# A change to a kernel

A Trainium2 kernel in Tile for eight cores. Each change is traced through the code before it is run; then its result is given, and at the end why.

## The inputs

From the reference program:

~~~python
D_MODEL = 2048
BATCH = 1
SEQ = 256
DEPTH = 2
HEAD_DIM = 128
N_HEADS = D_MODEL // HEAD_DIM
D_MIX = N_HEADS * HEAD_DIM
FOX_HEADS = N_HEADS // 2
NSA_HEADS = N_HEADS - FOX_HEADS
NSA_KV_HEADS = 2
NSA_GROUP = NSA_HEADS // NSA_KV_HEADS
CMP_BLOCK = 32
CMP_STRIDE = 16
SEL_BLOCK = 64
SEL_TOPK = 16
WINDOW = 512
Q_BLOCK = 128
SEL_Q_CHUNK = 16
D_FF = 5632
CONV_WIDTH = 3
ROPE_THETA = 10000.0
FORGET_BIAS_INIT = 3.0
FORCE_BONUS = 1000.0
NEG_INF = -1e30
TINY = 1e-30
EPS = 1e-6
D_IN = 3 * FOX_HEADS * HEAD_DIM + FOX_HEADS + NSA_HEADS * HEAD_DIM + 6 * NSA_KV_HEADS * HEAD_DIM + 3 * NSA_HEADS
kernel_name = "hymba_fox_nsa_convffn_adaln"
_drawn_inputs = setup_float32
def setup_float32(seed: int = 0) -> dict:
    key = jax.random.key(0)
    ks = jax.random.split(key, 20)
    f32 = jnp.float32
    nrm = lambda k, shape, sc: jax.random.normal(k, shape, f32) * sc
    L, D, HD = DEPTH, D_MODEL, HEAD_DIM
    return {
        "x": nrm(ks[0], (BATCH, SEQ, D), 1.0),
        "c": nrm(ks[1], (BATCH, D), 1.0),
        "attn_norm_g": 1.0 + nrm(ks[2], (L, D), 0.01),
        "ffn_norm_g": 1.0 + nrm(ks[3], (L, D), 0.01),
        "w_ada": nrm(ks[4], (L, D, 6 * D), 0.5 * D ** -0.5),
        "b_ada": nrm(ks[5], (L, 6 * D), 0.01),
        "w_in": nrm(ks[6], (L, D, D_IN), D ** -0.5),
        "b_fgate": FORGET_BIAS_INIT + nrm(ks[7], (L, FOX_HEADS), 0.5),
        "cmp_pos_k": nrm(ks[8], (L, CMP_BLOCK, HD), 0.02),
        "cmp_pos_v": nrm(ks[9], (L, CMP_BLOCK, HD), 0.02),
        "w_cmp1_k": nrm(ks[10], (L, CMP_BLOCK * HD, HD), (CMP_BLOCK * HD) ** -0.5),
        "w_cmp2_k": nrm(ks[11], (L, HD, HD), HD ** -0.5),
        "w_cmp1_v": nrm(ks[12], (L, CMP_BLOCK * HD, HD), (CMP_BLOCK * HD) ** -0.5),
        "w_cmp2_v": nrm(ks[13], (L, HD, HD), HD ** -0.5),
        "w_out": nrm(ks[14], (L, D_MIX, D), D_MIX ** -0.5),
        "w_up": nrm(ks[15], (L, D, 2 * D_FF), D ** -0.5),
        "conv_w": nrm(ks[16], (L, CONV_WIDTH, 2 * D_FF), CONV_WIDTH ** -0.5),
        "conv_b": nrm(ks[17], (L, 2 * D_FF), 0.01),
        "w_down": nrm(ks[18], (L, D_FF, D), D_FF ** -0.5),
        "final_norm_g": 1.0 + nrm(ks[19], (D,), 0.01),
    }
def setup_float32(seed=0):
    import zlib
    import numpy as np
    out = dict(_drawn_inputs(seed))
    spreads = {}
    factors = {'attn_norm_g': 8.0,
     'ffn_norm_g': 8.0,
     'b_ada': 3.967,
     'cmp_pos_k': 8.0,
     'cmp_pos_v': 30.48,
     'conv_b': 8.0,
     'final_norm_g': 34.213}
    for name, (base, spread) in spreads.items():
        noise = np.random.default_rng([zlib.crc32(name.encode()), seed]).standard_normal(out[name].shape)
        drawn = base * np.exp(spread * noise) if base else spread * noise
        out[name] = __import__('jax').numpy.asarray(drawn.astype(out[name].dtype))
    for name, factor in factors.items():
        out[name] = (out[name] * factor).astype(out[name].dtype)
    return out
def setup_inputs():
    return {k: jnp.asarray(v).astype(jnp.bfloat16) for k, v in setup_float32(0).items()}
~~~

## The kernel

This version passes the check below. Parts that the changes do not touch are left out, as marked.

~~~python
import math
import numpy as np
import ml_dtypes
import concourse.bass as bass
import concourse.tile as tile
from concourse import mybir
BF = mybir.dt.bfloat16
F32 = mybir.dt.float32
HF = mybir.dt.float16
ACT = mybir.ActivationFunctionType
ALU = mybir.AluOpType
AX = mybir.AxisListType
GROUPS = [list(range(8))]
DEPTH = 2
ET = mybir.EngineType
MANUAL = {ET.PE, ET.SP, ET.DVE, ET.Activation}
ADA_SLOT = {(0, 0): 0, (0, 1): 1, (0, 3): 0, (0, 2): 1, (0, 4): 2, (0, 5): 0, (1, 0): 1, (1, 1): 2, (1, 3): 0, (1, 2): 1, (1, 4): 2, (1, 5): 0}
EPS = 1e-6
TINY = 1e-30
KV0 = 4104
NG0 = 5640
FF0 = 3072
NQ0 = 3080
LNEXP = "natural_log_exp_and_others"
CORES = ("core_a", "core_b", "hbm")
# ... lines 26 to 45 left out
    rope = np.concatenate([c2, s2], 1)
    ident = np.concatenate([np.ones((128, 256)), np.zeros((128, 256))], 1)
    ropek = np.stack([rope, ident]).astype(np.float32)
# ... lines 49 to 61 left out
def kernel(tc, ins, outs):
    nc = tc.nc
    PE, DVE, SC, POOL, SP = nc.tensor, nc.vector, nc.scalar, nc.gpsimd, nc.sync
# ... lines 65 to 68 left out
    SC.preload_act_table_set(LNEXP)
    r = SP.partition_id()
    rv = DVE.partition_id()
    gv = DVE.snap(rv // 4)
    from contextlib import ExitStack
    with ExitStack() as st:
        cp = st.enter_context(tc.tile_pool(name="const", bufs=1))
        wp = st.enter_context(tc.tile_pool(name="wts", bufs=1))
        kp = st.enter_context(tc.tile_pool(name="work", bufs=1))
        k2 = st.enter_context(tc.tile_pool(name="work2", bufs=2))
        gp = st.enter_context(tc.tile_pool(name="gath", bufs=1))
        pp = st.enter_context(tc.tile_pool(name="psum", bufs=8, space=bass.MemoryType.PSUM))
        st.enter_context(tc.manual_schedule(engines=MANUAL))
        def psum(shape, dt=F32):
            return pp.tile(shape, dt, name="ps", tag="ps")
        def dma(out, in_, eng=None):
            (eng or SP).dma_start(out=out, in_=in_)
        rs_ = SC.partition_id()
        raw = cp.tile([48, 128], BF, name="raw")
        cvr = cp.tile([88, 128], BF, name="cvr")
        raw2 = cp.tile([18, 128], BF, name="raw2")
        cb = cp.tile([128, 416], BF, name="cb")
        xtok = k2.tile([128, 2, 256], BF, name="xtok", tag="rt1")
        bfg = cp.tile([128, 2], BF, name="bfg")
        R_C, R_BA, R_AN, R_FN, R_GF, R_PK, R_PV = 0, 16, 40, 44, 0, 2, 10
        dma(xtok[:], ins["x"][0].rearrange("(t p) f -> p t f", p=128))
        dma(cb[:], cb_d[:, :])
        dma(raw[R_C:R_C + 16, :], ins["c"][0, :].rearrange("(k p) -> k p", p=128), SC)
        for l in range(DEPTH):
            dma(raw[R_BA + 12 * l:R_BA + 12 * l + 12, :],
                ins["b_ada"][l].rearrange("(m q) -> m q", m=6)[:, bass.ds(256 * rs_, 256)].rearrange("m (j p) -> m j p", p=128), SC)
        dma(raw[R_AN:R_AN + 4, :], ins["attn_norm_g"].rearrange("l (j p) -> (l j) p", p=128), SC)
        dma(raw[R_FN:R_FN + 4, :], ins["ffn_norm_g"].rearrange("l (j p) -> (l j) p", p=128))
        ident = cb[:, 0:128]
        mask = cb[:, 128:256]
        cmask = cb[:, 256:286]
        vmask = cp.tile([128, 2], F32, name="vmask")
        def small_loads():
            yield dma(bfg[:], ins["b_fgate"].rearrange("l o -> (l o)").unsqueeze(0).partition_broadcast(128).rearrange("q a b -> q (a b)"))
            yield dma(raw2[R_PK:R_PK + 8, :], ins["cmp_pos_k"].rearrange("l a p -> (l a) p"))
            yield dma(raw2[R_PV:R_PV + 8, :], ins["cmp_pos_v"].rearrange("l a p -> (l a) p"))
            yield dma(raw2[R_GF:R_GF + 2, :], ins["final_norm_g"].rearrange("(j p) -> j p", p=128))
            for l in range(DEPTH):
                o = 44 * l
                w3 = ins["conv_w"][l].rearrange("j (b q) -> j b q", b=2)
                b3 = ins["conv_b"][l].rearrange("(b q) -> b q", b=2)
                for b in range(2):
                    yield dma(cvr[o + 15 * b:o + 15 * b + 15, :], w3[:, b, bass.ds(704 * r, 640)].rearrange("j (t p) -> j t p", p=128))
                    yield dma(cvr[o + 40:o + 43, 64 * b:64 * b + 64], w3[:, b, bass.ds(704 * r + 640, 64)])
                    yield dma(cvr[o + 43:o + 44, 64 * b:64 * b + 64], b3[b:b + 1, bass.ds(704 * r + 640, 64)])
                yield dma(cvr[o + 30:o + 40, :], b3[:, bass.ds(704 * r, 640)].rearrange("b (t p) -> b t p", p=128))
        small = small_loads()
        def load_ada(l, m, n=8):
            w = wp.tile([128, 16, 256], BF, name=f"wada{m}", tag=f"wada{ADA_SLOT[l, m]}")
            off = m * 2048 + 256 * r
            s = 16 // n
            for q in range(n):
                if (l, m) == (0, 3):
                    next(small, None)
                dma(w[:, s * q:s * q + s, :], ins["w_ada"][l, q * 128 * s:(q + 1) * 128 * s, bass.ds(off, 256)].rearrange("(k p) f -> p k f", p=128))
            return w
        def load_win(l, n8=8):
            src = ins["w_in"][l]
            un = (r + 2 * (r // 2)) % 10
            w = {}
            def piece(name, pieces):
                tot = sum(n for _, n in pieces)
                t = wp.tile([128, 16, tot], BF, name=f"w_{name}", tag=f"w_{name}")
                o = 0
                for off, n in pieces:
                    cnt = n8 if n == 128 else max(n8 // 2, 1) if n == 64 else 2 if n8 > 2 else 1
                    for q in range(cnt):
                        k0, k1 = 16 // cnt * q, 16 // cnt * (q + 1)
                        next(small, None)
                        dma(t[:, k0:k1, o:o + n], src[k0 * 128:k1 * 128, bass.ds(off, n)].rearrange("(k p) f -> p k f", p=128))
                    o += n
                w[name] = t
# ... lines 146 to 148 left out
            if l == 0:
                dma(ropeq[:], cf_d[:, :])
            w1 = wp.tile([128, 2, 4, 128], BF, name="w1", tag="w1")
            w2 = wp.tile([128, 2, 128], BF, name="w2", tag="w2")
            for i, s in enumerate(("k", "v")):
                dma(w1[:, i], ins[f"w_cmp1_{s}"][l].rearrange("(a p) e -> p a e", p=128))
                dma(w2[:, i], ins[f"w_cmp2_{s}"][l])
            w["w1"], w["w2"] = w1, w2
            piece("fk", [(1024 + 128 * r, 128)])
            piece("fq", [(128 * r, 128)])
            return w
        def load_out(l):
            w = wp.tile([128, 16, 256], BF, name="wout", tag="wout")
            for q in range(8):
                next(small, None)
                dma(w[:, 2 * q:2 * q + 2, :], ins["w_out"][l, q * 256:(q + 1) * 256].rearrange("(k p) f -> p k f", p=128))
            return w
        def load_up_gate(l):
            w = wp.tile([128, 16, 768], BF, name="wug", tag="wug")
            src = ins["w_up"][l].rearrange("(k p) f -> p k f", p=128)
            for k in range(16):
                if k % 4 == 0:
                    dma(w[:, k:k + 4, 704:768], src[:, k:k + 4, bass.ds(5632 + 640 + 704 * r, 64)])
                dma(w[:, k, 0:704], src[:, k, bass.ds(704 * r, 704)])
            return w
        def load_up_val(l):
            w = wp.tile([128, 16, 640], BF, name="wuv", tag="wuv")
            src = ins["w_up"][l].rearrange("(k p) f -> p k f", p=128)
            for k in range(16):
                dma(w[:, k, :], src[:, k, bass.ds(5632 + 704 * r, 640)])
            return w
        def load_down(l):
            w = wp.tile([128, 5, 2048], BF, name="wdn", tag="wdn")
            wt = wp.tile([64, 2048], BF, name="wdnt", tag="wdnt")
            src = ins["w_down"][l]
            dma(wt[:], src[640:704, :])
            for i in range(5):
                for a, n in ((0, 704), (704, 704), (1408, 640)):
                    dma(w[:, i, a:a + n], src[128 * i:128 * i + 128, a:a + n])
            return w, wt
        wada = {}
        wada[0] = [load_ada(0, 0, 2), load_ada(0, 1, 2)]
        ropek = cp.tile([128, 512], F32, name="ropek")
        dma(ropek[:], ropek_d[bass.ds((r + 2) // 8, 1)].rearrange("o p f -> (o p) f"))
        ropeq = cp.tile([128, 512], F32, name="ropeq")
        win = {0: load_win(0, 2)}
# ... lines 195 to 201 left out
        wuv = {0: load_up_val(0)}
        wada[0][5] = load_ada(0, 5)
        wdn = {0: load_down(0)}
        epst = cp.tile([128, 1], F32, name="epst")
        DVE.memset(epst[:], EPS)
        ones_b = cp.tile([128, 128], BF, name="ones_b")
        DVE.memset(ones_b[:], 1.0)
        ones_f = cp.tile([128, 128], F32, name="ones_f")
        DVE.memset(ones_f[:], 1.0)
        DVE.tensor_copy(vmask[:], cb[:, 286:288])
        nth = cp.tile([128, 256], HF, name="nth")
        DVE.tensor_copy(nth[:, 0:128], cb[:, 288:416])
        DVE.memset(nth[:, 128:256], -1.0)
        identh = cp.tile([128, 128], HF, name="identh")
        DVE.tensor_copy(identh[:], ident)
        xT = k2.tile([128, 2, 256], F32, name="xT", tag="xT")
        pst = psum([128, 4, 128], BF)
        for t in range(2):
            for j in range(2):
                PE.transpose(pst[:, 2 * j + t, :], xtok[:, t, j * 128:(j + 1) * 128], ident)
        DVE.tensor_copy(xT[:].rearrange("p j f -> p (j f)"), pst[:].rearrange("p a f -> p (a f)"))
        class Round:
            def __init__(self, stream, outs, sems=None):
                self.outs = outs
                self.ctx = tc.collective(replica_groups=GROUPS, shared_outs=outs, sems=sems or len(outs), stream=stream)
                self.cc = self.ctx.__enter__()
            def send(self, i, in_ap, pattern="R p f -> S p R f", form="repeat"):
                out, sem = self.outs[i], self.cc.sems[i]
                inc = self.cc.remote_dma_broadcast_einops(out, in_ap, remote_sem=sem, **{form: pattern})
                self.cc.wait_inc(sem, inc, acquire=[out])
            def close(self):
                self.ctx.__exit__(None, None, None)
        prev = {}
        def norm_round(stream, width=258, sems=None, before=()):
            H = [gp.tile([128, 8, width], HF, name=f"H{j}", tag=f"H{j}") for j in range(2)]
            sg = gp.tile([8, 256], F32, name="sg", tag="sg")
            return H, sg, Round(stream, [H[0][:], H[1][:], sg[:], *before], sems)
        def send_ssq(xT, rnd):
            sq = kp.tile([128, 2, 256], BF, name="sq", tag="Vn")
            ps = psum([128, 256])
            for j in range(2):
                SC.activation(sq[:, j, :], xT[:, j, :], ACT.Square)
                PE.matmul(ps[:], lhsT=ones_b[:], rhs=sq[:, j, :], start=(j == 0), stop=(j == 1))
            row = gp.tile([1, 256], F32, name="row", tag="row")
            SC.copy(row[:], ps[0:1, :])
            rnd.send(2, row[:], "R p f -> S (R p) f")
        def stats(sg, last=False):
            ps = psum([128, 258])
            if not last:
                PE.matmul(ps[:, 0:256], lhsT=ones_f[0:8, :], rhs=sg[:], start=True, stop=True)
            for t in range(2):
                PE.matmul(ps[:, 256 + t:257 + t], lhsT=sg[:, t * 128:(t + 1) * 128], rhs=ones_f[0:8, 0:1], start=True, stop=True)
            c = slice(256, 258) if last else slice(0, 258)
            ms = kp.tile([128, 258], F32, name="ms", tag="Kn")
            SC.activation(ms[:, c], ps[:, c], ACT.Ln, scale=1.0 / 2048.0, bias=epst[:])
            rs = kp.tile([128, 258], F32, name="rs", tag="rs")
            SC.activation(rs[:, c], ms[:, c], ACT.Exp, scale=-0.5)
            rf = None
            if prev:
                rf = kp.tile([128, 258], F32, name="rf", tag="rf")
                DVE.tensor_tensor(rf[:, c], rs[:, c], prev["sd"][:, c], op=ALU.mult)
            if not last:
                sd = kp.tile([128, 258], F32, name="sd", tag="sd")
                SC.activation(sd[:], ms[:], ACT.Exp, scale=0.5)
                prev["rs"], prev["sd"] = rs, sd
            return rf
        first = norm_round("na", sems=16)
# ... lines 269 to 271 left out
        par = cp.tile([128, 48], F32, name="par")
        DVE.tensor_copy(par[:], psr[:])
        c_raw = par[:, R_C:R_C + 16]
        par2 = cp.tile([128, 18], F32, name="par2")
        gfin = par2[:, 0:2]
        cwf = cp.tile([128, DEPTH, 4, 11], F32, name="cwf")
        cws = cp.tile([128, DEPTH, 11], F32, name="cws")
# ... lines 279 to 287 left out
        ce = cp.tile([128, 16], F32, name="ce")
# ... lines 289 to 292 left out
        cact = cp.tile([128, 16], HF, name="cact")
        DVE.tensor_tensor(cact[:], ce[:], c_raw, op=ALU.mult)
        def conv_params():
            psc = psum([128, 88], BF)
            PE.transpose(psc[:], cvr[:], ident[0:88, 0:88])
            for l in range(DEPTH):
                o = 44 * l
                DVE.tensor_copy(cwf[:, l, 0:3, 0:5], psc[:, o:o + 15].rearrange("p (j t) -> p j t", j=3))
                DVE.tensor_copy(cwf[:, l, 0:3, 6:11], psc[:, o + 15:o + 30].rearrange("p (j t) -> p j t", j=3))
                DVE.tensor_copy(cwf[:, l, 3, 0:5], psc[:, o + 30:o + 35])
                DVE.tensor_copy(cwf[:, l, 3, 6:11], psc[:, o + 35:o + 40])
                DVE.tensor_copy(cwf[:, l, :, 5], psc[:, o + 40:o + 44])
                DVE.tensor_tensor(cws[:, l, :], cwf[:, l, 0, :], cwf[:, l, 1, :], op=ALU.add)
                DVE.tensor_tensor(cws[:, l, :], cws[:, l, :], cwf[:, l, 2, :], op=ALU.add)
        mods = {l: cp.tile([128, 6, 2], F32, name=f"mods{l}") for l in range(DEPTH)}
        def ada(l, ms):
            ps = psum([128, 2 * len(ms)])
            for i, m in enumerate(ms):
                for j in range(2):
                    for k in range(16):
                        PE.matmul(ps[:, 2 * i + j:2 * i + j + 1], lhsT=wada[l][m][:, k, j * 128:(j + 1) * 128], rhs=cact[:, k:k + 1], start=(k == 0), stop=(k == 15))
            for i, m in enumerate(ms):
                late.append((mods[l][:, m, :], ps[:, 2 * i:2 * i + 2], smalls[l]["bada"][:, m, :]))
        late = []
        def flush():
            for out, a, b in late:
                DVE.tensor_tensor(out, a, b, op=ALU.add)
            late.clear()
        def gprime(l, which):
            flush()
            t = k2.tile([128, 2], F32, name="gpr", tag="gpr")
            DVE.scalar_tensor_tensor(t[:], mods[l][:, 1 + 3 * which, :], 1.0, smalls[l]["gn"][which], op0=ALU.add, op1=ALU.mult)
            return t
        class Norm:
            def __init__(self, l, which, rnd=None):
                self.l, self.which = l, which
                self.g = gprime(l, which)
                self.h = kp.tile([128, 2, 258], HF, name="h", tag="h")
                DVE.tensor_copy(self.h[:, :, 256:258], mods[l][:, 3 * which, :].unsqueeze(2).to_broadcast([128, 2, 2]))
                self.H, self.sg, self.rnd = rnd or norm_round("nf" if which else "na")
                self.rf = None
            def feed(self, xT, j):
                DVE.scalar_tensor_tensor(self.h[:, j, 0:256], xT[:, j, :], self.g[:, j:j + 1], prev["rs"][:, 0:256], op0=ALU.mult, op1=ALU.mult)
                self.send(j)
            def feed_full(self, xT, j):
                h32 = k2.tile([128, 256], F32, name="zn", tag="zn")
                DVE.scalar_tensor_tensor(h32[:], xT[:, j, :], self.g[:, j:j + 1], prev["rs"][:, 0:256], op0=ALU.mult, op1=ALU.mult)
                SC.activation(self.h[:, j, 0:256], h32[:], ACT.Identity, bias=mods[self.l][:, 3 * self.which, j:j + 1])
                self.send(j)
            def send(self, j):
                self.rnd.send(j, self.h[:, j, :])
            def done(self, xT):
                send_ssq(xT, self.rnd)
                self.rnd.close()
            def __call__(self, k, a=0, b=256):
                return self.H[k % 2][:, k // 2, a:b]
        KORD = [2 * i for i in range(8)] + [2 * i + 1 for i in range(8)]
        gvs = SC.snap(rs_ // 4)
        def attention(l, xT, H, folded):
            w, sm = win[l], smalls[l]
            Gt = gp.tile([128, 2064], HF, name="G", tag="ac2")
            G = Gt[:, 0:2048].rearrange("p (r f) -> p r f", r=8)
            GV = gp.tile([128, 8, 128], HF, name="GV", tag="gv")
            OF = gp.tile([128, 8, 256], HF, name="OF", tag="ga0")
            CG = gp.tile([128, 8, 60], F32, name="CG", tag="CG")
            ON = gp.tile([128, 8, 256], HF, name="ON", tag="ga1")
# ... lines 359 to 362 left out
            def mm(name, ks, a, b):
                if name not in pz:
                    pz[name] = psum([128, 196 if name[:3] == "tok" else N1])
                for i, k in enumerate(ks):
                    if name[:3] == "tok":
                        t = int(name[3])
                        lhsT, rhs = H(k, t * 128, (t + 1) * 128), w["tok"][:, k, :]
                    else:
                        lhsT, rhs = w[name][:, k, :], H(k, 0, N1)
                    PE.matmul(pz[name][:], lhsT=lhsT, rhs=rhs, start=(a and i == 0), stop=(b and i == len(ks) - 1))
            zs = {}
            def shift_of(name, scale=1.0):
                if folded:
                    z = kp.tile([128, 1], F32, name=f"zs_{name}", tag=f"zs_{name}")
                    SC.activation(z[:], pz[name][:, 256:257], ACT.Copy, scale=scale)
                    zs[name] = z
            def scaled(name):
                zn = k2.tile([128, 256], F32, name="zn", tag="zn")
                DVE.tensor_tensor(zn[:], pz[name][:, 0:256], rf[:, 0:256], op=ALU.mult)
                return zn
            def rope(name, tab, out):
                t1 = k2.tile([128, 256], F32, name="rt1", tag="rt1")
                t2 = k2.tile([128, 256], F32, name="rt2", tag="rt2")
                if folded:
                    zn = scaled(name)
                    b = zs[name]
                    DVE.scalar_tensor_tensor(t1[:], zn[:], b[:], tab[:, 0:256], op0=ALU.add, op1=ALU.mult)
                    DVE.scalar_tensor_tensor(t2[0:64, :], zn[64:128, :], b[64:128], tab[64:128, 256:512], op0=ALU.add, op1=ALU.mult)
                    DVE.scalar_tensor_tensor(t2[64:128, :], zn[0:64, :], b[0:64], tab[0:64, 256:512], op0=ALU.add, op1=ALU.mult)
                else:
                    ps = pz[name]
                    DVE.tensor_tensor(t1[:], ps[:], tab[:, 0:256], op=ALU.mult)
                    DVE.tensor_tensor(t2[0:64, :], ps[64:128, :], tab[64:128, 256:512], op=ALU.mult)
                    DVE.tensor_tensor(t2[64:128, :], ps[0:64, :], tab[0:64, 256:512], op=ALU.mult)
                DVE.tensor_tensor(out, t1[:], t2[:], op=ALU.add)
            def fox_unit(name, out, scale):
                if folded:
                    zn = scaled(name)
                    SC.activation(out, zn[:], ACT.Identity, bias=zs[name][:], scale=scale)
                else:
                    SC.activation(out, pz[name][:], ACT.Copy, scale=scale)
            def tok_out(t, out, a, b):
                ps = pz[f"tok{t}"]
                if folded:
                    DVE.scalar_tensor_tensor(out, ps[:, a:b], rf[:, 256 + t:257 + t], zst[:, a:b], op0=ALU.mult, op1=ALU.add)
                elif a == 64:
                    SC.copy(out, ps[:, a:b])
                else:
                    DVE.tensor_copy(out, ps[:, a:b])
            first = ("A", "tok0", "tok1", "nq")
            if folded:
                for n in first:
                    mm(n, ev, True, False)
                mm("A", od, False, True)
                shift_of("A")
                H.rf = stats(H.sg)
                pzt = psum([128, 196])
                for i, k in enumerate(KORD):
                    PE.matmul(pzt[:], lhsT=H(k, 256, 257).to_broadcast([128, 128]), rhs=w["tok"][:, k, :], start=(i == 0), stop=(i == 15))
                zst = kp.tile([128, 196], F32, name="zst", tag="zst")
                SC.copy(zst[:], pzt[:])
                for n in first[1:]:
                    mm(n, od, False, True)
            else:
                for n in first:
                    mm(n, KORD, True, True)
            shift_of("nq")
            rf = H.rf
            kvp = kp.tile([128, 384], HF, name="kvp", tag="kvp")
            rope("A", ropek, kvp[:, 0:256])
            rnd.send(0, kvp[:, 0:256])
            for t in range(2):
                tok_out(t, kvp[:, 256 + 64 * t:320 + 64 * t], 0, 64)
            rnd.send(1, kvp[:, 256:384])
            gl = kp.tile([128, 2, 4], F32, name="gl", tag="gl")
            for t in range(2):
                tok_out(t, gl[:, t, :], 192, 196)
            y = kp.tile([128, 2], F32, name="y", tag="y")
            DVE.tensor_scalar(y[:], gl[:, :, 0], sm["bf"], None, op0=ALU.add)
            gt = kp.tile([128, 2, 3], F32, name="gt", tag="gt")
            DVE.tensor_scalar(gt[:], gl[:, :, 1:4], -1.0, 80.0, op0=ALU.mult, op1=ALU.min)
            na = kp.tile([128, 2], F32, name="na", tag="na")
# ... lines 445 to 448 left out
            nqT = kp.tile([128, 256], HF, name="nqT", tag="nqT")
            rope("nq", ropeq, nqT[:])
            mm("fk", KORD, True, True)
            shift_of("fk")
            mm("fq", ev, True, False)
            logf = kp.tile([128, 2], F32, name="logf", tag="logf")
            lhl = kp.tile([128, 2, 2], HF, name="lhl", tag="lhl")
            vt = kp.tile([128, 2, 128], HF, name="vt", tag="vt")
            def gate_ops():
                DVE.scalar_tensor_tensor(logf[:], y[:], 0.0, na[:], op0=ALU.min, op1=ALU.subtract)
                DVE.tensor_copy(lhl[:, :, 0], logf[:])
                DVE.tensor_tensor(lhl[:, :, 1], logf[:], lhl[:, :, 0], op=ALU.subtract)
                DVE.tensor_scalar(gt[:], gt[:], 1.0, None, op0=ALU.add)
            fkT = kp.tile([128, 256], HF, name="fkT", tag="fkT")
            fqT = kp.tile([128, 256], HF, name="fqT", tag="fqT")
# ... lines 464 to 467 left out
            if l == 0:
                psq = psum([128, 18], BF)
                PE.transpose(psq[:], raw2[:], ident[0:18, 0:18])
                DVE.tensor_copy(par2[:], psq[:])
            ck = kp.tile([128, 2, 2, 15, 4], HF, name="ck", tag="ck")
            for kind in range(2):
                for hd in range(2):
                    src = Gt[:, bass.ds(4 * rv + 256 * (6 * kind + hd), 240)].rearrange("p (n s) -> p n s", s=16)[:, :, 0:4]
                    DVE.tensor_tensor(ck[:, kind, hd], src, sm["pos"][kind].unsqueeze(1).to_broadcast([128, 15, 4]), op=ALU.add)
            pc = psum([128, 2, 30])
            for kind in range(2):
                for a in range(4):
                    PE.matmul(pc[:, kind, :], lhsT=w["w1"][:, kind, a, :], rhs=ck[:, kind, :, :, a], start=(a == 0), stop=(a == 3))
            mm("fq", od, False, True)
            Kn = kp.tile([128, 2, 256], HF, name="Kn", tag="Kn")
            Vn = kp.tile([128, 2, 2, 128], HF, name="Vn", tag="Vn")
            for kind in range(2):
                SC.copy(Kn[:, kind, :], G[:, bass.ds(gvs + (2 + 2 * kind), 1), :].rearrange("p o f -> p (o f)"))
            fox_unit("fk", fkT[:], 1.0)
            cpart = kp.tile([128, 60], F32, name="cpart", tag="cpart")
            DVE.tensor_copy(cpart[:], pc[:].rearrange("p a b -> p (a b)"))
            rnd.send(2, cpart[:])
            rnd.close()
            nf = norm_round("nf", before=(OF[:], ON[:]))
# ... lines 492 to 500 left out
            S1 = psum([128, 2, 256])
            PE.matmul(S0[:], lhsT=nqT[:, 0:128], rhs=Kn[:, :, 0:128], start=True, stop=False)
            for kind in range(2):
                PE.matmul(S0[:, kind, :], lhsT=ident, rhs=mask, start=False, stop=(kind == 1))
            PE.matmul(S1[:], lhsT=nqT[:, 128:256], rhs=Kn[:], start=True, stop=False)
            for kind in range(2):
                PE.matmul(S1[:, kind, 128:256], lhsT=ident, rhs=mask, start=False, stop=(kind == 1))
            S = psum([128, 384])
            def decay(out, t, n):
                for i in range(2):
                    PE.matmul(out, lhsT=lhl[:, t, i:i + 1].to_broadcast([128, 128]), rhs=nth[:, 0:n], start=(t == 0 and i == 0), stop=False)
# ... lines 512 to 519 left out
            nmx = kp.tile([128, 8], F32, name="nmx", tag="nmx")
            sums = kp.tile([128, 8], F32, name="sums", tag="sums")
            rr = kp.tile([128, 8], F32, name="rr", tag="rr")
            def softmax_piece(P, S_ap, col):
                SC.activation(P, S_ap, ACT.Exp, bias=nmx[:, col:col + 1], accum_out=sums[:, col:col + 1])
            def negmax(cols, S_ap):
                DVE.tensor_reduce(nmx[:, cols], S_ap, axis=AX.X, op=ALU.max, negate=True)
            def inv(c0, c1, gi=None):
                o, i = rr[:, c0:c1], sums[:, c0:c1]
                if gi is None:
                    DVE.tensor_scalar(o, i, TINY, None, op0=ALU.max)
                else:
                    if c1 - c0 == 4:
                        o, i = (v.rearrange("p (t k) -> p t k", t=2) for v in (o, i))
                    DVE.scalar_tensor_tensor(o, i, TINY, gi, op0=ALU.max, op1=ALU.mult)
                DVE.reciprocal(rr[:, c0:c1], rr[:, c0:c1])
            def transposed(P):
                pt = psum([128, 384], HF)
                for b in range(3):
                    PE.transpose(pt[:, b * 128:(b + 1) * 128], P[:, b * 128:(b + 1) * 128], identh[:])
                return pt
            def scale_p(P, c0, c1):
                DVE.tensor_scalar(P[:, 0:128], P[:, 0:128], rr[:, c0:c0 + 1], None, op0=ALU.mult)
                DVE.tensor_scalar(P[:, 128:384], P[:, 128:384], rr[:, c1:c1 + 1], None, op0=ALU.mult)
            Ps = [kp.tile([128, 384], HF, name=f"Ps{kind}", tag=f"Ps{kind}") for kind in range(2)]
            Pf = kp.tile([128, 384], HF, name="Pf", tag="Pf")
# ... lines 546 to 556 left out
            u = kp.tile([128, 2, 15], F32, name="u", tag="u")
            for kind in range(2):
                DVE.tensor_reduce(u[:, kind, :], CG[:, :, bass.ds(gv * 15 + 30 * kind, 15)].rearrange("p r n -> p n r"), axis=AX.X, op=ALU.add)
            t1 = kp.tile([128, 2, 15], F32, name="gt1", tag="gt1")
# ... lines 561 to 569 left out
            ge = kp.tile([128, 2, 15], HF, name="ge", tag="ge")
# ... lines 571 to 573 left out
            pv = psum([15, 128])
            PE.matmul(pv[:], lhsT=ge[:, 1, :], rhs=w["w2"][:, 1, :], start=True, stop=True)
            PTf = kp.tile([128, 384], HF, name="PTf", tag="PTf")
            DVE.tensor_copy(PTf[:], pt[:])
            kcT = kp.tile([128, 15], HF, name="kcT", tag="kcT")
            SC.copy(kcT[:], pk[:])
            vc = kp.tile([15, 128], HF, name="vc", tag="vc")
            SC.copy(vc[:], pv[:])
            Sc = psum([128, 2, 15])
            for t in range(2):
                PE.matmul(Sc[:, t, :], lhsT=ident, rhs=cmask[:, 15 * t:15 * t + 15], start=True, stop=False)
                PE.matmul(Sc[:, t, :], lhsT=nqT[:, t * 128:(t + 1) * 128], rhs=kcT[:], start=False, stop=True)
            po = psum([128, 256])
            PE.matmul(po[:], lhsT=vt[:, 0, :], rhs=PTf[:, 0:256], start=True, stop=False)
            PE.matmul(po[:, 128:256], lhsT=vt[:, 1, :], rhs=PTf[:, 256:384], start=False, stop=True)
            scale_p(Ps[0], 2, 4)
            pt0 = transposed(Ps[0])
            negmax(slice(6, 8), Sc[:])
            of = kp.tile([128, 256], HF, name="of", tag="of")
            SC.copy(of[:], po[:])
            rnd.send(3, of[:])
            Pc = kp.tile([128, 2, 15], HF, name="Pc", tag="Pc")
            for t in range(2):
# ... lines 597 to 604 left out
            for kind in range(2):
                for hf in range(2):
                    SC.copy(Vn[:, kind, :, hf * 64:(hf + 1) * 64],
                            GV[:, bass.ds(gvs * 2 + (4 * kind + hf), 1), :].rearrange("p o (t c) -> p (o t) c", t=2))
            PTs = [kp.tile([128, 384], HF, name=f"PT{kind}", tag=f"PT{kind}") for kind in range(2)]
            SC.copy(PTs[0][:], pt0[:])
            PTc = kp.tile([15, 256], HF, name="PTc", tag="PTc")
            DVE.tensor_copy(PTs[1][:], pt1[:])
            DVE.tensor_copy(PTc[:], ptc[:])
            pon = psum([128, 256])
            for kind in range(2):
                PE.matmul(pon[:], lhsT=Vn[:, kind, 0, :], rhs=PTs[kind][:, 0:256], start=(kind == 0), stop=False)
                PE.matmul(pon[:, 128:256], lhsT=Vn[:, kind, 1, :], rhs=PTs[kind][:, 256:384], start=False, stop=False)
            PE.matmul(pon[:], lhsT=vc[:], rhs=PTc[:], start=False, stop=True)
            on = kp.tile([128, 256], HF, name="on", tag="on")
            SC.copy(on[:], pon[:])
            rnd.send(4, on[:])
            nx = k2.tile([128, 2, 256], F32, name="xT", tag="xT")
            pss = [psum([128, 256]) for _ in range(2)]
            def proj(half, j):
                O = (OF, ON)[half]
                for hh in range(8):
                    PE.matmul(pss[j][:], lhsT=wout[l][:, 8 * half + hh, j * 128:(j + 1) * 128], rhs=O[:, hh, :],
                              start=(half == 0 and hh == 0), stop=(half == 1 and hh == 7))
# ... lines 629 to 632 left out
            N = Norm(l, 1, nf)
            flush()
            for j in range(2):
                proj(1, j)
                DVE.scalar_tensor_tensor(nx[:, j, :], pss[j][:], mods[l][:, 2, j:j + 1], xT[:, j, :], op0=ALU.mult, op1=ALU.add)
                N.feed(nx, j)
            N.done(nx)
            return nx, N
        acts = cp.tile([128, 5, 256], BF, name="acts")
        actt = cp.tile([64, 256], BF, name="actt")
        def ffn(l, xT, H, round_, nxt, mid):
            cw = smalls[l]["cw"]
            ev, od = KORD[:8], KORD[8:]
            pu = {}
            def mm(ti, ks, a, b):
                if ti not in pu:
                    pu[ti] = psum([128, 257])
                for i, k in enumerate(ks):
                    wt = wug[l][:, k, ti * 128:(ti + 1) * 128] if ti < 6 else wuv[l][:, k, (ti - 6) * 128:(ti - 5) * 128]
                    PE.matmul(pu[ti][:], lhsT=wt, rhs=H(k, 0, 257), start=(a and i == 0), stop=(b and i == len(ks) - 1))
            mm(5, ev, True, False)
            mm(0, ev, True, False)
            mm(5, od, False, True)
            rf = stats(H.sg)
            SC.preload_act_table_set("silu_and_others")
            mm(0, od, False, True)
            def up(ti):
                if ti not in pu:
                    mm(ti, KORD, True, True)
                ps = pu[ti]
                u = k2.tile([128, 258], F32, name="ub", tag="zn")
                DVE.tensor_scalar(u[:, 0:2], ps[:, 256:257].to_broadcast([128, 2]), -1.0, None, op0=ALU.mult)
                cb2 = k2.tile([128, 1], F32, name="cb2", tag="cb2")
                DVE.tensor_scalar(cb2[:], ps[:, 256:257], cws[:, l, ti:ti + 1], cw[:, 3, ti:ti + 1], op0=ALU.mult, op1=ALU.add)
                DVE.tensor_tensor(u[:, 2:258], ps[:, 0:256], rf[:, 0:256], op=ALU.mult)
                y0 = k2.tile([128, 256], F32, name="y0", tag="rt1")
                SC.activation(y0[:], u[:, 2:258], ACT.Identity, scale=cw[:, 2, ti:ti + 1], bias=cb2[:])
                def finish():
                    y1 = k2.tile([128, 256], F32, name="y1", tag="rt2")
                    DVE.scalar_tensor_tensor(y1[:], u[:, 1:257], cw[:, 1, ti:ti + 1], y0[:], op0=ALU.mult, op1=ALU.add)
                    y2 = kp.tile([128, 256], F32, name=f"y2_{ti % 3}", tag=("Ps0", "Ps1", "PTf")[ti % 3])
                    DVE.scalar_tensor_tensor(y2[:], u[:, 0:256], cw[:, 0, ti:ti + 1], y1[:], op0=ALU.mult, op1=ALU.add)
                    return y2
                return finish
            sgs = {}
            def after(ti, fin):
                y = fin()
                if ti == 5:
                    sg = k2.tile([128, 256], F32, name="sgt", tag="sgt")
                    SC.activation(sg[64:128, :], y[0:64, :], ACT.Silu)
                    DVE.tensor_tensor(actt[:], sg[64:128, :], y[64:128, :], op=ALU.mult)
                elif ti < 5:
                    sg = kp.tile([128, 256], F32, name=f"sg{ti}", tag=("lfb", "Kn", "Vn", "PT0", "PT1")[ti])
                    SC.activation(sg[:], y[:], ACT.Silu)
                    sgs[ti] = sg
                else:
                    i = ti - 6
                    DVE.tensor_tensor(acts[:, i, :], sgs[i][:], y[:], op=ALU.mult)
            pend = None
            for ti in (5, 0, 1, 2, 3, 4, 6, 7, 8, 9, 10):
                fin = up(ti)
                if pend:
                    after(*pend)
                pend = (ti, fin)
            wd, wt = wdn[l]
            YP = [gp.tile([128, 8, 256], HF, name=f"yp{j}", tag=("ac2", "ac3")[j]) for j in range(2)]
            YR = [gp.tile([128, 8, 256], HF, name=f"yr{j}", tag=("ga0", "ga1")[j]) for j in range(2)]
            rr = round_(YR[0][:], YR[1][:])
            rnd = rr[2]
            def kmm(ps, d, j, ks, a, b):
                c = slice((2 * d + j) * 128, (2 * d + j + 1) * 128)
                for i in ks:
                    lhsT, rhs = (wt[:, c], actt[:]) if i == 5 else (wd[:, i, c], acts[:, i, :])
                    PE.matmul(ps, lhsT=lhsT, rhs=rhs, start=(a and i == ks[0]), stop=(b and i == ks[-1]))
            turn = [0]
            def evac(j, d, n, ps):
                if turn[0] % 2:
                    SC.copy(YP[j][:, d:d + n, :], ps)
                else:
                    DVE.tensor_copy(YP[j][:, d:d + n, :], ps)
                turn[0] += 1
            early = [psum([128, 256]) for _ in range(4)]
            for d in range(4):
                kmm(early[d][:], d, 0, (5, 0, 1, 2, 3), True, False)
            after(*pend)
            tc.keep_in_program_order(SC.preload_act_table_set(LNEXP))
            for d in range(4):
                kmm(early[d][:], d, 0, (4,), False, True)
                evac(0, d, 1, early[d][:])
            for j in range(2):
                for d in range(0 if j else 4, 8, 2):
                    ps = psum([128, 2, 256])
                    for e in range(2):
                        kmm(ps[:, e, :], d + e, j, (5, 0, 1, 2, 3, 4), True, True)
                    evac(j, d, 2, ps[:])
                rnd.send(3 + j, YP[j][:], "R p S f -> S p R f", "rearrange")
            mid()
            flush()
            N = nxt(rr)
            nx = k2.tile([128, 2, 256], F32, name="xT", tag="xT")
            for j in range(2):
                ps = psum([128, 256])
                for q in range(8):
                    PE.matmul(ps[:], lhsT=identh[:], rhs=YR[j][:, q, :], start=(q == 0), stop=(q == 7))
                DVE.scalar_tensor_tensor(nx[:, j, :], ps[:], mods[l][:, 5, j:j + 1], xT[:, j, :], op0=ALU.mult, op1=ALU.add)
                N.feed(nx, j)
            N.done(nx)
            return nx, N
        plan = {(0, 1): [3], (0, 2): [2], (0, 3): [4], (1, 1): [3], (1, 2): [2], (1, 3): [4]}
        def slot(l, i):
            flush()
            if (l, i) == (0, 2):
                conv_params()
            for m in plan.get((l, i), []):
                ada(l, [m])
        class Final:
            def __init__(self, rnd):
                self.Y, self.sg, self.rnd = rnd
            def feed(self, xT, j):
                yT = k2.tile([128, 256], HF, name="yT", tag="yT")
                DVE.scalar_tensor_tensor(yT[:], xT[:, j, :], gfin[:, j:j + 1], prev["rs"][:, 0:256], op0=ALU.mult, op1=ALU.mult)
                pst = psum([128, 2, 128], HF)
                for t in range(2):
                    PE.transpose(pst[:, t, :], yT[:, t * 128:(t + 1) * 128], identh[:])
                yk = gp.tile([128, 256], HF, name="yk", tag=f"yk{j}")
                DVE.tensor_copy(yk[:], pst[:].rearrange("p t f -> p (t f)"))
                self.rnd.send(j, yk[:])
            def done(self, xT):
                send_ssq(xT, self.rnd)
                self.rnd.close()
# ... lines 763 to 765 left out
        N = Norm(0, 0, first)
# ... lines 767 to 769 left out
        for l in range(DEPTH):
            xT, N = attention(l, xT, N, l > 0)
            if l == 0:
# ... lines 773 to 778 left out
                wuv[1] = load_up_val(1)
                wdn[1] = load_down(1)
                wada[1][5] = load_ada(1, 5)
            def mid():
                if l == 0:
                    ada(0, [5])
                    ada(1, [0, 1])
                else:
                    ada(1, [5])
            xT, N = ffn(l, xT, N, lambda *b: norm_round("na", 256 if l else 258, before=b),
                        Final if l else lambda rnd: Norm(1, 0, rnd), mid)
        rf = stats(N.sg, last=True)
        for t in range(2):
            o = gp.tile([128, 8, 2, 128], BF, name="o", tag=f"ga{t}")
            for j in range(2):
                src = N.Y[j][:].rearrange("p r (t f) -> p r t f", t=2)[:, :, t, :]
                if j:
                    DVE.tensor_scalar(o[:, :, j, :], src, rf[:, 256 + t:257 + t], None, op0=ALU.mult)
                else:
                    SC.activation(o[:, :, j, :], src, ACT.Copy, scale=rf[:, 256 + t:257 + t])
            dma(outs[0][0, t * 128:(t + 1) * 128, :], o[:].rearrange("p r j f -> p (r j f)"), (SP, SC)[t])
~~~

## The check

Each version is built for the chip and then run in the instruction-level simulator with its race detector on. The run must end, and the outputs must be finite and agree with the reference within bounds. A version can fail by a data race, a semaphore race, a deadlock, NaN or inf, wrong values, a read of memory that it has not written, or a refusal by the build. The simulator fills memory that was never written with NaN and refuses most reads of bytes that still belong to an earlier tile. Tile gives a tile its slot at its first write; tiles of one tag take their slots in the order in which the code first writes them, while other ready work may be reordered; a deadlock over slots is found when the kernel is built.

## Change 1, to the kernel above

~~~diff
--- before.py
+++ after.py
@@ -81,8 +81,13 @@
         st.enter_context(tc.manual_schedule(engines=MANUAL))
         def psum(shape, dt=F32):
             return pp.tile(shape, dt, name="ps", tag="ps")
+        loads, label = {}, [None]
         def dma(out, in_, eng=None):
-            (eng or SP).dma_start(out=out, in_=in_)
+            i = (eng or SP).dma_start(out=out, in_=in_)
+            loads.setdefault(label[0], []).append(i)
+        def hold(name, n, inst):
+            tc.add_manual_dep(loads[name][n].ins, inst.ins.name,
+                              mybir.DependencyInfo(mybir.DependencyClass.Sync, mybir.DependencyReason.DATA), reason="exchange first")
         rs_ = SC.partition_id()
         raw = cp.tile([48, 128], BF, name="raw")
         cvr = cp.tile([88, 128], BF, name="cvr")
@@ -119,6 +124,7 @@
                 yield dma(cvr[o + 30:o + 40, :], b3[:, bass.ds(704 * r, 640)].rearrange("b (t p) -> b t p", p=128))
         small = small_loads()
         def load_ada(l, m, n=8):
+            label[0] = f"ada{l}{m}"
             w = wp.tile([128, 16, 256], BF, name=f"wada{m}", tag=f"wada{ADA_SLOT[l, m]}")
             off = m * 2048 + 256 * r
             s = 16 // n
@@ -132,6 +138,7 @@
             un = (r + 2 * (r // 2)) % 10
             w = {}
             def piece(name, pieces):
+                label[0] = f"{name}{l}"
                 tot = sum(n for _, n in pieces)
                 t = wp.tile([128, 16, tot], BF, name=f"w_{name}", tag=f"w_{name}")
                 o = 0
@@ -158,12 +165,14 @@
             piece("fq", [(128 * r, 128)])
             return w
         def load_out(l):
+            label[0] = f"out{l}"
             w = wp.tile([128, 16, 256], BF, name="wout", tag="wout")
             for q in range(8):
                 next(small, None)
                 dma(w[:, 2 * q:2 * q + 2, :], ins["w_out"][l, q * 256:(q + 1) * 256].rearrange("(k p) f -> p k f", p=128))
             return w
         def load_up_gate(l):
+            label[0] = f"ug{l}"
             w = wp.tile([128, 16, 768], BF, name="wug", tag="wug")
             src = ins["w_up"][l].rearrange("(k p) f -> p k f", p=128)
             for k in range(16):
@@ -172,20 +181,22 @@
                 dma(w[:, k, 0:704], src[:, k, bass.ds(704 * r, 704)])
             return w
         def load_up_val(l):
+            label[0] = f"uv{l}"
             w = wp.tile([128, 16, 640], BF, name="wuv", tag="wuv")
             src = ins["w_up"][l].rearrange("(k p) f -> p k f", p=128)
             for k in range(16):
                 dma(w[:, k, :], src[:, k, bass.ds(5632 + 704 * r, 640)])
             return w
         def load_down(l):
+            label[0] = f"dn{l}"
             w = wp.tile([128, 5, 2048], BF, name="wdn", tag="wdn")
-            wt = wp.tile([64, 2048], BF, name="wdnt", tag="wdnt")
             src = ins["w_down"][l]
-            dma(wt[:], src[640:704, :])
+            dma(wdt[0:64, :], src[640:704, :])
             for i in range(5):
                 for a, n in ((0, 704), (704, 704), (1408, 640)):
                     dma(w[:, i, a:a + n], src[128 * i:128 * i + 128, a:a + n])
-            return w, wt
+            return w
+        wdt = cp.tile([128, 2048], BF, name="wdt")
         wada = {}
         wada[0] = [load_ada(0, 0, 2), load_ada(0, 1, 2)]
         ropek = cp.tile([128, 512], F32, name="ropek")
@@ -202,6 +213,10 @@
         wuv = {0: load_up_val(0)}
         wada[0][5] = load_ada(0, 5)
         wdn = {0: load_down(0)}
+        label[0] = None
+        actt = cp.tile([128, 256], BF, name="actt")
+        POOL.memset(actt[64:128, :], 0.0)
+        POOL.memset(wdt[64:128, :], 0.0)
         epst = cp.tile([128, 1], F32, name="epst")
         DVE.memset(epst[:], EPS)
         ones_b = cp.tile([128, 128], BF, name="ones_b")
@@ -232,6 +247,7 @@
             def close(self):
                 self.ctx.__exit__(None, None, None)
         prev = {}
+        last_row = [None]
         def norm_round(stream, width=258, sems=None, before=()):
             H = [gp.tile([128, 8, width], HF, name=f"H{j}", tag=f"H{j}") for j in range(2)]
             sg = gp.tile([8, 256], F32, name="sg", tag="sg")
@@ -243,7 +259,7 @@
                 SC.activation(sq[:, j, :], xT[:, j, :], ACT.Square)
                 PE.matmul(ps[:], lhsT=ones_b[:], rhs=sq[:, j, :], start=(j == 0), stop=(j == 1))
             row = gp.tile([1, 256], F32, name="row", tag="row")
-            SC.copy(row[:], ps[0:1, :])
+            last_row[0] = SC.copy(row[:], ps[0:1, :])
             rnd.send(2, row[:], "R p f -> S (R p) f")
         def stats(sg, last=False):
             ps = psum([128, 258])
@@ -394,7 +410,7 @@
                     DVE.tensor_tensor(t1[:], ps[:], tab[:, 0:256], op=ALU.mult)
                     DVE.tensor_tensor(t2[0:64, :], ps[64:128, :], tab[64:128, 256:512], op=ALU.mult)
                     DVE.tensor_tensor(t2[64:128, :], ps[0:64, :], tab[0:64, 256:512], op=ALU.mult)
-                DVE.tensor_tensor(out, t1[:], t2[:], op=ALU.add)
+                return DVE.tensor_tensor(out, t1[:], t2[:], op=ALU.add)
             def fox_unit(name, out, scale):
                 if folded:
                     zn = scaled(name)
@@ -429,7 +445,9 @@
             shift_of("nq")
             rf = H.rf
             kvp = kp.tile([128, 384], HF, name="kvp", tag="kvp")
-            rope("A", ropek, kvp[:, 0:256])
+            gi = rope("A", ropek, kvp[:, 0:256])
+            if l:
+                hold("ada13", 6, gi)
             rnd.send(0, kvp[:, 0:256])
             for t in range(2):
                 tok_out(t, kvp[:, 256 + 64 * t:320 + 64 * t], 0, 64)
@@ -485,7 +503,9 @@
                 SC.copy(Kn[:, kind, :], G[:, bass.ds(gvs + (2 + 2 * kind), 1), :].rearrange("p o f -> p (o f)"))
             fox_unit("fk", fkT[:], 1.0)
             cpart = kp.tile([128, 60], F32, name="cpart", tag="cpart")
-            DVE.tensor_copy(cpart[:], pc[:].rearrange("p a b -> p (a b)"))
+            gi = DVE.tensor_copy(cpart[:], pc[:].rearrange("p a b -> p (a b)"))
+            if l:
+                hold("ada12", 2, gi)
             rnd.send(2, cpart[:])
             rnd.close()
             nf = norm_round("nf", before=(OF[:], ON[:]))
@@ -590,7 +610,9 @@
             pt0 = transposed(Ps[0])
             negmax(slice(6, 8), Sc[:])
             of = kp.tile([128, 256], HF, name="of", tag="of")
-            SC.copy(of[:], po[:])
+            gi = SC.copy(of[:], po[:])
+            if l:
+                hold("ug1", 0, gi)
             rnd.send(3, of[:])
             Pc = kp.tile([128, 2, 15], HF, name="Pc", tag="Pc")
             for t in range(2):
@@ -617,7 +639,9 @@
                 PE.matmul(pon[:, 128:256], lhsT=Vn[:, kind, 1, :], rhs=PTs[kind][:, 256:384], start=False, stop=False)
             PE.matmul(pon[:], lhsT=vc[:], rhs=PTc[:], start=False, stop=True)
             on = kp.tile([128, 256], HF, name="on", tag="on")
-            SC.copy(on[:], pon[:])
+            gi = SC.copy(on[:], pon[:])
+            if l:
+                hold("ug1", 4, gi)
             rnd.send(4, on[:])
             nx = k2.tile([128, 2, 256], F32, name="xT", tag="xT")
             pss = [psum([128, 256]) for _ in range(2)]
@@ -637,9 +661,10 @@
                 DVE.scalar_tensor_tensor(nx[:, j, :], pss[j][:], mods[l][:, 2, j:j + 1], xT[:, j, :], op0=ALU.mult, op1=ALU.add)
                 N.feed(nx, j)
             N.done(nx)
+            if l:
+                hold("ug1", 10, last_row[0])
             return nx, N
         acts = cp.tile([128, 5, 256], BF, name="acts")
-        actt = cp.tile([64, 256], BF, name="actt")
         def ffn(l, xT, H, round_, nxt, mid):
             cw = smalls[l]["cw"]
             ev, od = KORD[:8], KORD[8:]
@@ -680,7 +705,7 @@
                 if ti == 5:
                     sg = k2.tile([128, 256], F32, name="sgt", tag="sgt")
                     SC.activation(sg[64:128, :], y[0:64, :], ACT.Silu)
-                    DVE.tensor_tensor(actt[:], sg[64:128, :], y[64:128, :], op=ALU.mult)
+                    DVE.tensor_tensor(actt[0:64, :], sg[64:128, :], y[64:128, :], op=ALU.mult)
                 elif ti < 5:
                     sg = kp.tile([128, 256], F32, name=f"sg{ti}", tag=("lfb", "Kn", "Vn", "PT0", "PT1")[ti])
                     SC.activation(sg[:], y[:], ACT.Silu)
@@ -694,7 +719,7 @@
                 if pend:
                     after(*pend)
                 pend = (ti, fin)
-            wd, wt = wdn[l]
+            wd = wdn[l]
             YP = [gp.tile([128, 8, 256], HF, name=f"yp{j}", tag=("ac2", "ac3")[j]) for j in range(2)]
             YR = [gp.tile([128, 8, 256], HF, name=f"yr{j}", tag=("ga0", "ga1")[j]) for j in range(2)]
             rr = round_(YR[0][:], YR[1][:])
@@ -702,7 +727,7 @@
             def kmm(ps, d, j, ks, a, b):
                 c = slice((2 * d + j) * 128, (2 * d + j + 1) * 128)
                 for i in ks:
-                    lhsT, rhs = (wt[:, c], actt[:]) if i == 5 else (wd[:, i, c], acts[:, i, :])
+                    lhsT, rhs = (wdt[:, c], actt[:]) if i == 5 else (wd[:, i, c], acts[:, i, :])
                     PE.matmul(ps, lhsT=lhsT, rhs=rhs, start=(a and i == ks[0]), stop=(b and i == ks[-1]))
             turn = [0]
             def evac(j, d, n, ps):
@@ -713,11 +738,12 @@
                 turn[0] += 1
             early = [psum([128, 256]) for _ in range(4)]
             for d in range(4):
-                kmm(early[d][:], d, 0, (5, 0, 1, 2, 3), True, False)
+                kmm(early[d][:], d, 0, (5, 0, 1, 2), True, False)
             after(*pend)
             tc.keep_in_program_order(SC.preload_act_table_set(LNEXP))
+            mid()
             for d in range(4):
-                kmm(early[d][:], d, 0, (4,), False, True)
+                kmm(early[d][:], d, 0, (3, 4), False, True)
                 evac(0, d, 1, early[d][:])
             for j in range(2):
                 for d in range(0 if j else 4, 8, 2):
@@ -726,7 +752,6 @@
                         kmm(ps[:, e, :], d + e, j, (5, 0, 1, 2, 3, 4), True, True)
                     evac(j, d, 2, ps[:])
                 rnd.send(3 + j, YP[j][:], "R p S f -> S p R f", "rearrange")
-            mid()
             flush()
             N = nxt(rr)
             nx = k2.tile([128, 2, 256], F32, name="xT", tag="xT")
@@ -787,6 +812,8 @@
                     ada(1, [5])
             xT, N = ffn(l, xT, N, lambda *b: norm_round("na", 256 if l else 258, before=b),
                         Final if l else lambda rnd: Norm(1, 0, rnd), mid)
+            if l == 0:
+                hold("fk1", 0, last_row[0])
         rf = stats(N.sg, last=True)
         for t in range(2):
             o = gp.tile([128, 8, 2, 128], BF, name="o", tag=f"ga{t}")
~~~

### Trace

**Step 1. Hunks in order.**
- `dma` records each load in `loads[label[0]]`. `hold` adds a Sync edge between a recorded load and a compute instruction.
- `load_ada`, `piece`, `load_out`, `load_up_gate`, `load_up_val`, `load_down` set labels.
- `load_down`: the tail tile `wt` (pool `wts`, tag `wdnt`, [64, 2048]) goes. Its DMA now writes `wdt[0:64, :]`, one [128, 2048] BF tile from `cp`. The return value is `w` alone.
- `actt` grows to 128 partitions and moves up. POOL zeroes rows 64 to 127 of `actt` and `wdt`.
- `last_row` keeps the `SC.copy` into `row`; `rope` returns its last add.
- Holds with `l == 1`: `ada13`[6] on the rope add, `ada12`[2] on `cpart`, `ug1`[0], [4], [10] on `of`, `on`, `row`.
- `ffn`: `actt[0:64]` is written; `kmm` with i == 5 uses `wdt` and `actt` over K=128; the early groups stop at chunk 2; `mid()` moves before the groups close.
- After `ffn(0)`: `hold("fk1", 0, last_row[0])`.

**Step 2. List indices.** `load_up_gate` issues 16 row loads plus 4 tails, so 20 entries; 0, 4 and 10 exist. `load_ada` defaults to 8 entries, so 6 and 2 exist unless an unprinted call passes a smaller n. `piece("fk", …)` with n8=8 gives 8 entries, and index 0 is its first load if `small` is spent. It has 4 + 2·7 = 18 items, drained by the layer-0 loads. No bad index in what is printed.

**Step 3. The K=128 tail.** Question: do rows 64 to 127 hold NaN at the first matmul? `POOL.memset(actt[64:128, :], 0.0)` and the same for `wdt` write them before any read, into SBUF, which POOL may write. `actt[0:64, :]` is written by DVE from `sg[64:128]` and `y[64:128]`, both starting in the same quadrant. Rows 0 to 63 of `wdt` come from the DMA. All 128 rows have a writer. Closed for NaN; which layer's rows 0 to 63 are read is a separate matter, taken in step 6.

**Step 4. The moved `mid()` and PSUM.** Four `early` tiles are open. In layer 0 `mid` asks for `psum([128, 2])` and `psum([128, 4])`, two more banks, so six of eight, beside the tiles of earlier ups, whose readers were already written. `ada` pushes the adds on `late`, and `flush()` runs after the down loop, so DVE reads those two banks later. The loop then takes `ps` tiles one after another from the remaining slots; the early slots free as `evac` reads them. DVE is in program order, but the `evac` reads precede the flush and need nothing of it. Two banks stay occupied until the flush and at least two others circulate. No cycle comes from banks. The early groups (5, 0, 1, 2) then (3, 4) keep start on 5 and stop on 4, each in its own bank, so accumulation is unchanged.

**Step 5. Direction of `hold`.** The call is `tc.add_manual_dep(loads[name][n].ins, inst.ins.name, …)` with reason "exchange first". An edge from an instruction to another's name makes the first wait for the second, as the same form is used to queue instructions behind one. So load `fk1`[0] waits for ffn(0)'s `row` copy. SP is in `MANUAL`, so it follows program order, and the Trainium skill's page on DMA says a semaphore wait for a DMA happens on the issuing sequencer before dispatch. Every later SP load stands behind a held one.

**Step 6. Who writes `wdt` before ffn(0) reads it?** Program order by hand:
- `wdn = {0: load_down(0)}` writes `wdt[0:64]` with layer 0.
- Loop, l = 0: `attention(0)` runs, then under `if l == 0:` come `wuv[1] = load_up_val(1)`, `wdn[1] = load_down(1)`, `wada[1][5] = load_ada(1, 5)`. Only then `ffn(0)`.
- `load_down(1)` executes `dma(wdt[0:64, :], src[640:704, :])` with layer 1, into the same tile.
- ffn(0): `kmm(early[0][:], 0, 0, (5, 0, 1, 2), True, False)` reads `wdt[:, c]`.

Before the change, layer 1's tail got its own tile under tag `wdnt`; its first write waited for the release of layer 0's tile, after ffn(0)'s last read. That wait left with the tile. Now there is one tile, and dependencies follow access history: the latest write before ffn(0)'s read is the layer-1 DMA. So ffn(0)'s first down matmul must wait for load_down(1)'s first DMA. If it did run, layer 0 would use layer 1's 64 tail rows per core, giving wrong values.

**Step 7. Can that DMA ever issue?** `hold("fk1", 0, …)` is called straight after `ffn(0)`, so the key `fk1` must exist by then, hence `load_win(1)` was called by then. Between `wdn[1] = load_down(1)` and that hold lie only `load_ada(1, 5)`, `mid` and `ffn(0)`, whose lines show no `load_win`. So the `fk1` loads come before load_down(1)'s DMA on SP, whatever the unprinted lines of that block contain. The circle:
1. `fk1`[0] on SP waits for ffn(0)'s `row` copy on SC.
2. `row` reads `ps` of `send_ssq`, made from `sq` of `nx`, which needs YR, sent from YP, evacuated from the down matmuls.
3. The first down matmul (i == 5) waits for load_down(1)'s write of `wdt`.
4. That write is behind `fk1`[0] on SP.

Each edge is certain, so no instruction in the circle can start.

**Step 8. A second circle without any hold.** Slot 0 of the ada tags goes (0,5), (1,3), (1,5). The (1,3) load must come before `load_ada(1, 5)`; its exact place is not printed, but if it precedes load_down(1), it waits for `ada(0, [5])`, in `mid`. `mid` stands on PE behind the early i == 5 matmuls, which wait for load_down(1)'s DMA, behind (1,3). That also closes, and does not rest on step 5. The `ug1` holds are a further block, since `ug1`[0] waits on attention(1).

**Step 9. Remaining holds.** Had the tail not been shared, `fk1`[0] waiting on ffn(0) would strand nothing ffn(0) needs, provided `wada[1][0]` and `wada[1][1]` load before it; those lines are left out. The other holds tie loads to attention(1) points whose inputs likewise depend on the unprinted load order.

**Step 10. Ranking.** The overwritten tail would give wrong values if the loads could proceed, but the matmul waiting for that very overwrite stands in a circle of waits through the SP queue, which is met first and on every schedule. The forecast is a deadlock, most probably found when the kernel is built; wrong values is the fallback if an ordering edge were weaker than traced.

Verdict before the run: it deadlocks (chance of passing: 3 in 100).

### Result

The version deadlocked.

~~~text
concourse.bass_interp.DeadlockException: Deadlock detected!
Core 0, ins I-977, InstDMACopy from kernel.py::86 deadlocked waiting for instruction I-1702, InstTensorCopy from kernel.py::262 to complete in instruction I-977
Core 0, ins I-978, InstDMACopy from kernel.py::86 deadlocked waiting for instruction I-977, InstDMACopy from kernel.py::86 to start in instruction I-978
Core 0, ins I-979, InstDMACopy from kernel.py::86 deadlocked waiting for instruction I-978, InstDMACopy from kernel.py::86 to start in instruction I-979
Core 0, ins I-987, InstDMACopy from kernel.py::86 deadlocked waiting for instruction I-986, InstDMACopy from kernels/kernel
~~~

## Trying a fix

Steps 6 and 7 found this. I-977 is likely `fk1`[0]; it waits for I-1702, the `row` copy at line 262, with I-978, I-979 behind it. The message is cut after I-987. Layer 1's tail must be written after ffn(0)'s reads; both other tiles, `acts` and `actt`, already are.

~~~diff
--- before.py
+++ after.py
@@ -192,5 +192,6 @@
             w = wp.tile([128, 5, 2048], BF, name="wdn", tag="wdn")
             src = ins["w_down"][l]
-            dma(wdt[0:64, :], src[640:704, :])
+            if l == 0:
+                dma(wdt[0:64, :], src[640:704, :])
             for i in range(5):
                 for a, n in ((0, 704), (704, 704), (1408, 640)):
@@ -815,4 +816,5 @@
             if l == 0:
                 hold("fk1", 0, last_row[0])
+                dma(wdt[0:64, :], ins["w_down"][1, 640:704, :])
         rf = stats(N.sg, last=True)
         for t in range(2):
~~~

With layer 1's tail written after ffn(0), the first down matmul waits only for layer 0's load and the memset, so the circle opens and the values are right. No space is added. The moved load ends the SP queue, behind holds on attention(1) alone, and only ffn(1)'s down matmuls need it. The remaining risk is the left-out load order: `wada[1][0]` and `wada[1][1]` must precede `fk1`, and another hold may close a second circle. Chance of passing: 84 in 100.

The patched version passed the check.

The run confirms that taking the layer-1 tail load out of the circle cures the fault with every hold kept; the patched version was not run on a chip. It gives up the tail's early place on SP. A slotted `wts` tile is another place to mend, untested. "ends the SP queue" is false: `(SP, SC)[t]` stores later. "attention(1) alone" omits `fk1`; "waits only" omits `actt`'s DVE write. That I-977 is `fk1`[0] is a guess at left-out order.

## Why change 1 failed

Two orders decide the case: a read waits for the last write traced before it, and SP starts its loads in program order. The first comes from the tile's access history, the second from `MANUAL`. Before the change each `load_down` call made its own `wdnt` tile, so `ffn(0)` read layer 0's tile, and no load had an added edge to a later result.

On a chip. The build stops while the instructions are being ordered, so no program exists and nothing reaches a chip.

The trace in hindsight. The forecast was right. Steps 6 and 7 decided it, and the direction of `hold` in step 5 is confirmed by the message.

Step 8's circle through ada slot 0 rests partly on left-out load order. It and a circle through the `ug1` holds both need layer 1's tail load ahead of `ffn(0)`'s reads, so the patched version has neither, though the `ug1` holds remain. Step 9 left open whether the remaining holds strand a load that is needed earlier; the patched version keeps every hold and passes. The wrong values named in step 10 were not run.

To carry over. When a per-layer tile with its own tag is replaced by one shared tile, check whether the next layer's load is written before the current layer's reads. If so, the current layer reads the next layer's data wherever the load can proceed; follow also what that load queues behind, above all loads newly held for a later result, since the read then waits for those too.
